# A change to a kernel

A Trainium2 kernel in Tile. Each change is traced through the code before it is run; then its result is given, and at the end why.

## The inputs

From the reference program:

~~~python
D_MODEL = 1024
BATCH = 1
SEQ = 256
DEPTH = 1
CTX_LEN = 256
GRID_W = 64
N_RET_HEADS = 4
RET_QK_DIM = 256
RET_V_DIM = 512
RET_CHUNK = 128
N_MLA_HEADS = 8
MLA_Q_RANK = 384
MLA_KV_RANK = 256
MLA_QK_NOPE = 128
MLA_QK_ROPE = 64
MLA_V_DIM = 128
Q_BLOCK = 128
N_EXPERTS = 32
TOP_K = 4
D_FF_EXPERT = D_MODEL
SWIGLU_LIMIT = 7.0
SWIGLU_ALPHA = 1.702
MOE_BLOCK = 128
ROPE_BASE = 10000.0
EPS = 1e-6
IN_COLS = (2 * N_RET_HEADS * RET_QK_DIM + 2 * N_RET_HEADS * RET_V_DIM
           + MLA_Q_RANK + MLA_KV_RANK + MLA_QK_ROPE + 2 * D_MODEL)
kernel_name = 'hybrid_retention_mla_moe_dit_block'
~~~

The reference program's inputs, by name, type and shape:

~~~text
x: float32 [1, 256, 1024]
c: float32 [1, 1024]
ctx: float32 [1, 256, 1024]
c_ctx: float32 [1024]
norm1_g: float32 [1, 1024]
norm2_g: float32 [1, 1024]
ada_w: float32 [1, 1024, 6144]
ada_b: float32 [1, 6144]
w_in: float32 [1, 1024, 8896]
ret_decay_fwd: float32 [1, 4]
ret_decay_bwd: float32 [1, 4]
mla_q_norm_g: float32 [1, 384]
mla_w_uq: float32 [1, 384, 1536]
mla_kv_norm_g: float32 [1, 256]
mla_w_ukv: float32 [1, 256, 2048]
w_branch_ret: float32 [1, 2048, 1024]
w_branch_mla: float32 [1, 1024, 1024]
w_out: float32 [1, 1024, 1024]
router_w: float32 [1, 1024, 32]
router_b: float32 [1, 32]
exp_w_gu: float32 [1, 32, 1024, 2048]
exp_b_gu: float32 [1, 32, 2048]
exp_w_down: float32 [1, 32, 1024, 1024]
exp_b_down: float32 [1, 32, 1024]
final_norm_g: float32 [1024]
~~~

## The kernel

This version passes the check below. Parts that the changes do not touch are left out, as marked.

~~~python
import math
from contextlib import ExitStack
import numpy as np
import concourse.bass as bass
import concourse.tile as tile
from concourse import mybir
from concourse._compat import with_exitstack
F32 = mybir.dt.float32
F32R = mybir.dt.float32r
BF = mybir.dt.bfloat16
I32 = mybir.dt.int32
AF = mybir.ActivationFunctionType
OP = mybir.AluOpType
AX = mybir.AxisListType
PSUM = bass.MemoryType.PSUM
D = 1024
T = 256
TA = 512
KD = D // 128
RH = 4
MH = 8
E = 32
CAP = 64
EG = 2
NBLK = T // CAP
RINGS = 3, 1, 4, 1
# ... lines 27 to 51 left out
def hybrid_block(ctx: ExitStack, tc: tile.TileContext, A, out, dbg=None):
    nc = tc.nc
    dbg = dbg or {}
    def enter(stack, name, bufs=1, **kw):
        return stack.enter_context(tc.tile_pool(name=name, bufs=bufs, **kw))
# ... lines 57 to 68 left out
    def pt_(shape=(128, 512), name="ps"):
        return psum[0].tile(list(shape), F32, name=name, bufs={"ps": 8 if len(psum) == 1 else 2, "gu": 2, "sum": 1}[name])
# ... lines 71 to 74 left out
    accp = enter(ctx, "accp", side="right")
    firsts = ExitStack()
    first = [enter(firsts, f"first{i}", side="right", reuse_waits="tile") for i in range(2)]
# ... lines 78 to 89 left out
    x0 = sp.tile([128, 4, D], F32, name="x0")
# ... lines 91 to 110 left out
    ident = cst.tile([128, 128], F32, name="ident")
    nc.vector.tensor_scalar(ident, jp, 0.0, None, op0=OP.is_equal)
# ... lines 113 to 116 left out
    one32 = cst.tile([128, E], F32, name="one32")
    nc.vector.memset(one32, 1.0)
    magic = cst.tile([128, 8], I32, name="magic")
    nc.vector.memset(magic, 0x5f3759df)
    slot = cst.tile([128, CAP], F32, name="slot")
    nc.gpsimd.iota(slot, pattern=[[1, CAP]], base=0, channel_multiplier=0,
                   allow_small_or_imprecise_dtypes=True)
    def transpose(dst, src):
        n = src.shape[0]
        nc.tensor.transpose(dst, src, ident[:n, :n])
    def rsqrt(p, ss, n, mul, name="rs_y"):
        v = p.tile([128, n], F32, name="rs_v")
        w = p.tile([128, n], F32, name="rs_w")
        y = p.tile([128, n], F32, name=name)
        t = p.tile([128, n], F32, name="rs_t")
        b = p.tile([128, n], I32, name="rs_b")
        nc.vector.tensor_scalar(v, ss, mul, EPS, op0=OP.mult, op1=OP.add)
        nc.vector.tensor_scalar(b, v.bitcast(I32), 1, None, op0=OP.logical_shift_right)
        nc.vector.tensor_scalar(w, v, -0.5, None, op0=OP.mult)
        nc.vector.tensor_tensor(y.bitcast(I32), magic[:, :n], b, op=OP.subtract)
        for _ in range(3):
            if n > 2:
                nc.vector.tensor_tensor(t, y, y, op=OP.mult)
                nc.vector.tensor_tensor(t, t, w, op=OP.mult)
                nc.vector.scalar_tensor_tensor(y, t, 1.5, y, op0=OP.add, op1=OP.mult)
                continue
            for i in range(n):
                c = slice(i, i + 1)
                nc.vector.scalar_tensor_tensor(t[:, c], y[:, c], w[:, c], y[:, c], op0=OP.mult, op1=OP.mult)
            for i in range(n):
                c = slice(i, i + 1)
                nc.vector.scalar_tensor_tensor(y[:, c], t[:, c], 1.5, y[:, c], op0=OP.add, op1=OP.mult)
        return y
# ... lines 150 to 153 left out
    rp = pt_()
# ... lines 155 to 164 left out
    def gain_cols():
        rp = pt_()
# ... lines 167 to 171 left out
        bp = pt_((128, 4, 16))
        for j in range(4):
            transpose(bp[:, j, 0:12], adab[:, 128 * j:128 * j + 128])
        for h in range(2):
            s = slice(4 * h, 4 * h + 4)
# ... lines 177 to 180 left out
    ada = fk.tile([128, 2, 2048], F32, name="ada")
# ... lines 182 to 184 left out
    def step(fn, spec=None):
        steps.append((spec, fn))
    def run_steps():
# ... lines 188 to 194 left out
        at = [0]
# ... lines 196 to 207 left out
        for spec, fn in steps:
# ... lines 209 to 213 left out
            if fn is None:
                continue
            if spec is None:
# ... lines 217 to 239 left out
    def split(src, n):
        wp.append(wp.pop(0))
        both = wp[-1].tile([128, 2, 1024], F32R, name="ws")
        hi, lo = both[:, 0], both[:, 1]
        nc.scalar.activation(hi[:, :n], src, AF.Copy)
        nc.vector.tensor_tensor(lo[:, :n], src, hi[:, :n].bitcast(F32), op=OP.subtract)
        return hi, lo
    def split_ps(hi, lo, ps):
        nc.scalar.activation(hi, ps, AF.Copy)
        nc.vector.tensor_tensor(lo, ps, hi.bitcast(F32), op=OP.subtract)
    def mm3(ps, a, b, start, stop):
        nc.tensor.matmul(ps, a[0], b[0], start=start, stop=False, skip_group_check=True)
        nc.tensor.matmul(ps, a[0], b[1], start=False, stop=False, skip_group_check=True)
        nc.tensor.matmul(ps, a[1], b[0], start=False, stop=stop, skip_group_check=True)
    B = {}
    def bank(*names, shape=(128, 512)):
        for n in names:
            B[n] = pt_(shape)
    sel = sp.tile([128, 2], F32, name="sel")
    def ada_begin():
        bank("ap0")
        nc.vector.tensor_reduce(sel, ident.rearrange("p (g r) -> p r g", g=4)[:, 0:2], axis=AX.X, op=OP.add)
    early = {}
    def early_tile(n):
        if n % 2 == 0:
            if n // 2 < 2:
                early[n // 2] = first[n // 2].tile([128, 2, 1024], F32, name="w")
            else:
                early[2] = accp.tile([128, 2, 2, D], F32, name="w")[:, 0]
        return early[n // 2][:, n % 2]
    def ada_quarter(q, k2s):
        for k2 in k2s:
            def f(w, k2=k2):
                for k in range(2):
                    kk = 2 * k2 + k
                    g = kk % 4
                    nc.tensor.matmul(B["ap0"][32 * g:32 * g + 32], sT[:, kk], w[:, 512 * k:512 * k + 512],
                                     start=(kk < 4), stop=(kk >= 4), skip_group_check=True)
            step(f, (A["ada_w"][0], 256 * k2, 2, [(256 * q, 256), (1024 + 256 * q, 256)], True,
                     (lambda n=4 * q + k2: early_tile(n)) if 4 * q + k2 < 6 else None))
    def ada_out():
        ap0 = B["ap0"]
        nc.vector.tensor_copy(ada0[:, 0:256], ap0[:, 0:256])
        nc.scalar.activation(ada0[:, 256:512], ap0[:, 256:512], AF.Copy)
    def ada_mod(q):
        ps = pt_((128, 2, 2, 2))
        for c in range(4):
            nc.tensor.matmul(ps[:, c // 2, c % 2], ada0[:, 128 * c:128 * c + 128], sel, start=True, stop=True)
        ks = slice(2 * q, 2 * q + 2)
        g = mod1[:, 0, :, ks]
        nc.vector.tensor_tensor(mod1[:, 1, :, ks], ps[:, 0].rearrange("p k r -> p r k"),
                                bsc[:, 1, None, ks].to_broadcast([128, 2, 2]), op=OP.add)
        nc.vector.tensor_tensor(g, ps[:, 1].rearrange("p k r -> p r k"),
                                g1c[:, None, ks].to_broadcast([128, 2, 2]), op=OP.mult)
        nc.vector.tensor_tensor(g, g, bsc[:, 0, None, ks].to_broadcast([128, 2, 2]), op=OP.add)
    def ada_start():
        nc.gpsimd.memset(ada, 0.0)
        nc.gpsimd.dma_start(ada[0:1].rearrange("o q n -> o (q n)"), A["ada_b"][:, 2048:6144])
    ada_start()
    ada_todo = [(q, k, i) for q in range(2) for k in range(KD) for i in range(2)]
    def more_ada(n):
        for _ in range(n):
            q, k, i = ada_todo.pop(0)
            def f(w, q=q, k=k, i=i):
                a = ada[:, q, 1024 * i:1024 * i + 1024]
# ... lines 305 to 307 left out
    def norm_factors():
        ss = sp.tile([128, 4], F32, name="ss")
        for t in range(4):
            junk = sp.tile([128, D], F32, name="junk")
            nc.scalar.activation(junk, x0[:, t], AF.Square, accum_out=ss[:, t:t + 1])
        return rsqrt(sp, ss, 4, 1.0 / D)
    def norm_rows(r1):
        for t in range(4):
            xt = x0[:, t]
            if t % 2:
                nc.scalar.activation(xt, xt, AF.Copy, scale=r1[:, t:t + 1])
            else:
                nc.vector.tensor_scalar(xt, xt, r1[:, t:t + 1], None, op0=OP.mult)
    def xn_transposes(k2):
        for u in range(2):
            ps = pt_((128, 2, 256))
# ... lines 324 to 328 left out
            if u:
                nc.scalar.activation(dst, ps, AF.Copy)
# ... lines 331 to 334 left out
    def modulate(u, ks):
        for k in ks:
            s = slice(256 * u, 256 * u + 256)
            hf = sp.tile([128, 256], F32, name="hf", bufs=4)
# ... lines 339 to 348 left out
    def block(jobs, k2, ks, hi, lo):
        for k in ks:
            kk = 2 * k2 + k
            for name, cut, t, a, b, first in jobs:
                s = slice(128 * t, 128 * t + 128)
                mm3(cut(B[name]), (hh[:, kk, s], hl[:, kk, s]), (hi[:, k, a:b], lo[:, k, a:b]),
                    start=(kk == 0 and first), stop=(kk == KD - 1))
    def whole(p):
        return p
    def filler(c0, names, done):
        got = {}
        def piece(kk):
            k = kk % 2
            def f(*w):
# ... lines 363 to 367 left out
                for t, n in enumerate(names):
                    s = slice(128 * t, 128 * t + 128)
# ... lines 370 to 378 left out
    def matmul2(names, wname, r0, c0, src, k0, first, last):
        def f(hi, lo):
            ah, al = src()
            for t in range(2):
                s = slice(128 * t, 128 * t + 128)
                for k in range(2):
                    mm3(B[names[t]], (ah[:, k0 + k, s], al[:, k0 + k, s]), (hi[:, k], lo[:, k]),
                        start=(first and k == 0), stop=(last and k == 1))
# ... lines 387 to 436 left out
        step(lambda q=q: block(cq_jobs, q, range(2), *got["cq"]))
# ... lines 438 to 442 left out
        step(lambda q=q: block(kv_jobs, q, range(1), *got["kv"]))
        ada_quarter(q + 1, range(2, 4))
        step(ada_out)
        step(lambda q=q: block(kv_jobs[:2], q, range(1, 2), *got["kv"]))
        step(lambda q=q: begin(q + 1))
        step(lambda q=q: block(kv_jobs[2:], q, range(1, 2), *got["kv"]))
    step(lambda: ahead.__setitem__(0, AHEAD))
    M, R = {}, {}
    def open_mla():
# ... lines 452 to 459 left out
        M["mT"] = [p.tile([128, MH, T], F32R, name="w") for p in first]
# ... lines 461 to 464 left out
        accs = accp.tile([128, 2, 2, D], F32, name="w")
# ... lines 466 to 468 left out
    def t2k(shape):
        turn[0] += 1
        if turn[0] % 6 < 2:
            return M["mp2"].tile(list(shape), F32, name="t2k", bufs=2)
# ... lines 473 to 479 left out
    def cq_norm():
# ... lines 481 to 484 left out
        for t in range(2):
            junk = t2k([128, 512])
            nc.scalar.activation(junk[:, :384], B[PCQ[t]][:, :384], AF.Square, accum_out=sq[:, t:t + 1])
        rq = rsqrt(mp, sq, 2, 1.0 / 384)
# ... lines 489 to 493 left out
    def cq_rows():
        cqh, cql = M["cq"]
        for t in range(2):
            ps = pt_((128, 3, 128))
# ... lines 498 to 500 left out
            nc.vector.tensor_tensor(f, ps, qgc[:, :, None].to_broadcast([128, 3, 128]), op=OP.mult)
            s = slice(128 * t, 128 * t + 128)
            split_ps(cqh[:, :, s], cql[:, :, s], f)
    def ckv_norm():
# ... lines 505 to 507 left out
        for t in range(4):
            junk = t2k([128, 512])
            nc.scalar.activation(junk[:, :256], B[PKV[t]][:, :256], AF.Square, accum_out=sk[:, t:t + 1])
        rk = rsqrt(mp, sk, 4, 1.0 / 256)
        M["n"] = []
        rows = mp.tile([128, 4, 256], F32, name="pth")
        for t in range(4):
# ... lines 515 to 517 left out
            else:
                nc.scalar.activation(n, B[PKV[t]][:, :256], AF.Copy, scale=rk[:, t:t + 1])
# ... lines 520 to 536 left out
    def ckv_rows():
        ckh, ckl = M["ck"]
        for u in range(2):
            ps = pt_((128, 2, 256))
# ... lines 541 to 543 left out
            s = slice(256 * u, 256 * u + 256)
            for k in range(2):
                nc.scalar.activation(ckh[:, k, s], ps[:, k], AF.Copy, scale=kvgc[:, k:k + 1])
                nc.vector.scalar_tensor_tensor(ckl[:, k, s], ps[:, k], kvgc[:, k:k + 1], ckh[:, k, s].bitcast(F32),
                                               op0=OP.mult, op1=OP.subtract)
    def kr_rows():
        ps = pt_()
        for t in range(4):
            transpose(ps[:, 128 * t:128 * t + 128], M["kr"][:, t].rearrange("p a b -> p (a b)"))
        nc.scalar.activation(M["krh"], ps, AF.Copy)
# ... lines 554 to 566 left out
    def q_up(quad, kks):
# ... lines 568 to 581 left out
        for k in kks:
            def f(hi, lo, k=k):
# ... lines 584 to 587 left out
                for p in range(2):
                    for i in range(2):
                        s = slice(192 * (2 * p + i), 192 * (2 * p + i) + 128)
                        mm3(B["pq%d" % p][:, i], (hi[:, 0, s], lo[:, 0, s]), (cqh[:, k], cql[:, k]),
                            start=(i + k == 0), stop=(k == 2))
                for t in range(2):
                    s = slice(128 * t, 128 * t + 128)
# ... lines 595 to 607 left out
    def q_rot(pair):
        ps = pt_((128, 4, 128))
# ... lines 610 to 612 left out
        nc.scalar.activation(qr, ps, AF.Copy)
        nc.vector.tensor_tensor(qr[64:128], ps[64:128], qr[64:128].bitcast(F32), op=OP.subtract)
        M["qr"] = qr
    def kv_up(pair):
        def f(*wkv):
            ckh, ckl = M["ck"]
            kn = []
            for i in range(2):
                pk = pt_()
                for k in range(2):
                    s = slice(256 * i, 256 * i + 128)
# ... lines 624 to 628 left out
            for u in range(2):
                pv = pt_((128, 2, 2, 128))
                for j in range(2):
                    t = 2 * u + j
                    s = slice(128 * t, 128 * t + 128)
# ... lines 634 to 636 left out
                us = slice(2 * u, 2 * u + 2)
# ... lines 638 to 640 left out
    def scores(pair):
        qnh, qnl = M["q", pair]
        M["pe"] = {}
        for t in range(2):
            s = slice(128 * t, 128 * t + 128)
            pss = [pt_(), pt_()]
            for i in range(2):
                mm3(pss[i], (qnh[:, i, s], qnl[:, i, s]), M["kn"][i], start=True, stop=False)
            for i in range(2):
                q = M["qr"][:, 2 * t + i]
                nc.tensor.matmul(pss[i], q, M["krh"], start=False, stop=False, skip_group_check=True)
                nc.tensor.matmul(pss[i], q, M["krl"], start=False, stop=True, skip_group_check=True)
            for i in range(2):
                psc = pss[i]
                st = M["mp2"].tile([128, 4], F32, name="smx", bufs=4)
                nc.vector.tensor_reduce(st[:, 0:1], psc, axis=AX.X, op=OP.max)
                nc.vector.tensor_scalar(st[:, 1:2], st[:, 0:1], -MLA_SCALE, None, op0=OP.mult)
                pe = t2k([128, TA])
                nc.scalar.activation(pe, psc, AF.Exp, bias=st[:, 1:2], scale=MLA_SCALE, accum_out=st[:, 2:3])
# ... lines 660 to 663 left out
    def attend_rows():
        pts = M["pts"] = [[M["mp"].tile([128, 4, 256], F32R, name=n) for n in ("pth", "ptl")],
               [M["mp2"].tile([128, 4, 256], F32R, name="kn") for _ in range(2)]]
        for i in range(2):
            for t in range(2):
                ps = pt_((128, 4, 128))
                for j in range(4):
                    transpose(ps[:, j], M["pe"][t, i][0][:, 128 * j:128 * j + 128])
                s = slice(128 * t, 128 * t + 128)
                split_ps(pts[i][0][:, :, s], pts[i][1][:, :, s], ps)
    def attend(pair):
        mTh, mTl = M["mT"]
        pts = M["pts"]
        for i in range(2):
            head = 2 * pair + i
            po = pt_()
# ... lines 680 to 708 left out
        step(lambda pair=pair: scores(pair))
# ... lines 710 to 719 left out
        step(lambda pair=pair: attend(pair))
# ... lines 721 to 746 left out
    def branch_mla_out(c):
        cs = slice(512 * c, 512 * c + 512)
        for t in range(2):
            a = M["acc"][:, t, cs]
# ... lines 751 to 757 left out
        step(lambda c=c: branch_mla_out(c))
    ret, ret_early = ExitStack(), ExitStack()
    rows_pool = ExitStack()
    def open_ret():
# ... lines 762 to 766 left out
        tabr = first[1].tile([128, 2048], F32, name="w")
# ... lines 768 to 775 left out
        R["ht"] = [htp.tile([128, 4, D], F32R, name=n) for n in ("hth", "htl")]
    def rows_back(ks, alone=False):
        for k in ks:
            for dst, srct in zip(R["ht"], (hh, hl)):
                ps = pt_((128, 4, 128))
                for t in range(4):
                    transpose(ps[:, t], srct[:, k, 128 * t:128 * t + 128].bitcast(F32))
                if srct is hh or alone:
                    nc.scalar.activation(dst[:, :, 128 * k:128 * k + 128], ps, AF.Copy)
                else:
                    nc.vector.tensor_copy(dst[:, :, 128 * k:128 * k + 128], ps)
    def r_rows():
        rh = R["qp"].tile([128, 4, 256], F32R, name="ath")
        rl = R["qp"].tile([128, 4, 256], F32R, name="atl")
        for t in range(2):
            ps = pt_((128, 4, 128))
            for j in range(4):
                transpose(ps[:, j], R["r"][t][:, 128 * j:128 * j + 128])
            s = slice(128 * t, 128 * t + 128)
            split_ps(rh[:, :, s], rl[:, :, s], ps)
        R["rr"] = rh, rl
    def branch(h, c, done, before=None):
# ... lines 798 to 808 left out
    def add_branch(h):
        def f(c, t, dst, ps):
            if h == 0:
                nc.scalar.activation(dst, ps, AF.Copy)
# ... lines 813 to 828 left out
    def rotate():
        R["ra"] = []
        for t in range(2):
# ... lines 832 to 836 left out
            nc.vector.tensor_tensor(ra, f.rearrange("p (q n) -> p q n", q=2),
                                    R["cos"][:, t][:, None].to_broadcast([128, 2, 256]), op=OP.mult)
            for i in range(2):
                nc.vector.tensor_tensor(rb[:, :, :, i], f5[:, :, :, 1 - i],
                                        s4[:, :, i][:, None].to_broadcast([128, 2, 2, 64]), op=OP.mult)
# ... lines 842 to 844 left out
        nc.scalar.activation(kc, B["ck"], AF.Copy)
        R["kc"] = kc
    def qk_rows():
        both = first[0].tile([128, 2, 4, 256], F32R, name="w")
        qkT = [both[:, i] for i in range(2)]
        kcT = [R["qe2"].tile([128, 2, 256], F32R, name=n) for n in ("gth", "gtl")]
        for t in range(2):
            ps = pt_((128, 4, 128))
            for j in range(4):
                transpose(ps[:, j], R["ra"][t].rearrange("p q n -> p (q n)")[:, 128 * j:128 * j + 128])
            s = slice(128 * t, 128 * t + 128)
            split_ps(qkT[0][:, :, s], qkT[1][:, :, s], ps)
        ps = pt_((128, 2, 256))
# ... lines 858 to 862 left out
    def ret_scores():
# ... lines 864 to 866 left out
        for u in range(2):
            pss = pt_((128, 2, 256))
            for j in range(2):
                s = slice(128 * j, 128 * j + 128)
# ... lines 871 to 874 left out
            us = slice(2 * u, 2 * u + 2)
# ... lines 876 to 878 left out
    def against_rows(q):
        ath, atl = R["at"]
        hth, htl = R["ht"]
        pgt = pt_((128, 2, 256))
        for i in range(2):
            ds_ = slice(256 * q + 128 * i, 256 * q + 128 * i + 128)
# ... lines 885 to 893 left out
    def ret_norm(h):
        so = R["qe"].tile([128, 2], F32, name="so")
        for t in range(2):
            junk = R["qe2"].tile([128, 512], F32, name="tg")
            nc.scalar.activation(junk, B[("po0", "po1")[t]], AF.Square, accum_out=so[:, t:t + 1])
        ro = rsqrt(R["qe"], so, 2, 1.0 / 512)
# ... lines 900 to 982 left out
        step(lambda h=h: ret_norm(h))
    def merge(c, t, dst, ps):
        m = M["acc"][:, t, 512 * c:512 * c + 512]
        nc.vector.scalar_tensor_tensor(dst, dst, 1.0, ps, op0=OP.add, op1=OP.mult)
# ... lines 987 to 994 left out
    def add_ring(n, order=None, others=(), **kw):
        new = [enter(ctx, f"ring{len(slots) + i}", reuse_waits="tile", **kw) for i in range(n)] + list(others)
        slots.extend(new[i] for i in order or range(len(new)))
        for _ in new:
            fetch()
    def load_gu(wgu, j):
        w = wtile()
        nc.sync.dma_start(w, wgu[256 * j:256 * j + 256].rearrange("(p r) n -> p (r n)", r=2))
        return w
    def load_down(wdn, j):
        w = wtile()
        nc.sync.dma_start(w, wdn[512 * j:512 * j + 512].rearrange("(p r) n -> p (r n)", r=4))
        return w
    def in_parts(src, j, nr, n):
        w = wtile()
        rows = src[128 * nr * j:128 * nr * j + 128 * nr].rearrange("(p r) n -> p r n", r=nr)
        for r in range(nr):
            nc.sync.dma_start(w[:, n * r:n * r + n], rows[:, r])
        return w
    fetched = []
    todo = [(f, A[name][0, e], i) for e in range(E)
            for f, name, n in ((load_gu, "exp_w_gu", 4), (load_down, "exp_w_down", 2)) for i in range(n)]
    todo[-6:] = [((lambda s, j: in_parts(s, j, 2, 2048)) if f is load_gu else (lambda s, j: in_parts(s, j, 4, 1024)), src, i)
                 for f, src, i in todo[-6:]]
    def fetch():
        f, src, i = todo.pop(0)
        fetched.append(f(src, i))
    def take(f, src, i):
        if src is not None:
            return f(src, i)
        if not fetched:
            fetch()
        return fetched.pop(0)
    nring = [0]
    def wtile():
        r = slots[nring[0] % len(slots)]
        nring[0] += 1
        return r.tile([128, 4096], F32, name="w")
    O = {}
    tmps = ExitStack()
    def open_ring():
        hps.close()
        firsts.close()
        add_ring(RINGS[0], side="right")
    def open_late():
        rows_pool.close()
        late = O["late"] = enter(ctx, "late", side="right", reuse_waits="tile")
        O["x"] = late.tile([128, 2, D], F32, name="x")
        nc.gpsimd.dma_start(O["x"], A["x"].rearrange("o (t p) d -> p (o t) d", p=128))
        O["rw"] = late.tile([128, KD, E], F32, name="ct")
        nc.gpsimd.dma_start(O["rw"].rearrange("p (j r) e -> p j r e", r=2),
                            A["router_w"][0].rearrange("(j p r) e -> p j r e", p=128, r=2))
        O["rbias"] = late.tile([128, E], F32, name="rbias")
# ... lines 1048 to 1053 stand in the diff
        ret_early.close()
        add_ring(RINGS[1], side="right")
        halves.append(enter(ctx, "halves", side="right", reuse_waits="tile"))
        both = halves[0].tile([128, 2, 2, KD // 2, T], F32R, name="w")
        for q in range(2):
            O["m", q] = both[:, q, 0], both[:, q, 1]
    halves = []
    def open_out():
        ret.close()
        dump("merged", M["acc"])
        O["tmp"] = enter(tmps, "tmp", side="right", reuse_waits="tile")
    def gates():
        mod2 = O["mod2"]
        rows = pt_()
        for g, part in enumerate((ada[:, 1, 0:512], ada[:, 1, 512:1024], ada[:, 0, 1024:1536], ada[:, 0, 1536:2048])):
            nc.tensor.matmul(rows[32 * g:32 * g + 32], one32, part, start=True, stop=True)
        row = O["late"].tile([128, 512], F32, name="xg", bufs=3)
        nc.scalar.activation(row, rows, AF.Copy)
        for i in range(2):
            ps = pt_()
            nc.tensor.matmul(ps, one32[:, 0:1].to_broadcast([128, 128]), ada[:, 0, 512 * i:512 * i + 512],
                             start=True, stop=True)
            nc.scalar.activation(O["gate1"][i], ps, AF.Copy)
        ps = pt_()
        for i in range(2):
# ... lines 1079 to 1084 stand in the diff
        for g in range(2):
            nc.vector.scalar_tensor_tensor(mod2[:, 0, 4 * g:4 * g + 4], pc[:, :, g, 0], 1.0, g2c[:, 4 * g:4 * g + 4],
                                           op0=OP.add, op1=OP.mult)
            nc.vector.tensor_copy(mod2[:, 1, 4 * g:4 * g + 4], pc[:, :, 2 + g, 0])
    def router_weights():
        mod2, rw, rbias = O["mod2"], O["rw"], O["rbias"]
        ps = pt_()
        for k in range(KD):
            nc.tensor.matmul(ps[:, :E], mod2[:, 1, k:k + 1].to_broadcast([128, 128]), rw[:, k],
                             start=(k == 0), stop=(k == KD - 1))
        nc.vector.tensor_tensor(rbias, rbias, ps[:, :E], op=OP.add)
        nc.vector.tensor_tensor(rw, rw, mod2[:, 0][:, :, None].to_broadcast([128, KD, E]), op=OP.mult)
    def merged_rows(q):
        mh, ml = O["m", q]
        for k2 in range(2):
            ps = pt_((128, 2, 256))
            for i in range(2):
                k = 4 * q + 2 * k2 + i
                for t in range(2):
                    transpose(ps[:, i, 128 * t:128 * t + 128], M["acc"][:, t, 128 * k:128 * k + 128])
            o = slice(2 * k2, 2 * k2 + 2)
            nc.scalar.activation(mh[:, o], ps, AF.Copy, scale=0.5)
            nc.vector.scalar_tensor_tensor(ml[:, o], ps, 0.5, mh[:, o].bitcast(F32), op0=OP.mult, op1=OP.subtract)
    def w_out(q, c):
        for k2 in range(2 * q, 2 * q + 2):
            matmul2((("y00", "y01"), ("y10", "y11"))[c], "w_out", 256 * k2, 512 * c, lambda: O["m", q],
                    2 * (k2 - 2 * q), k2 == 0, k2 == 3)
    def residual(c):
        x = O["x"]
        cs = slice(512 * c, 512 * c + 512)
        if c == 0:
            O["ty"] = O["late"].tile([128, 512], F32, name="xg", bufs=3)
        for t in range(2):
            ty = O["ty"]
            nc.vector.tensor_tensor(ty, B[("y%d0" % c, "y%d1" % c)[t]], O["gate1"][c], op=OP.mult)
            nc.vector.tensor_tensor(x[:, t, cs], x[:, t, cs], ty, op=OP.add)
    def load_bdn():
        O["bdn"] = O["late"].tile([128, 512], F32, name="xg", bufs=3)
        for h in range(2):
            nc.scalar.dma_start(O["bdn"][64 * h:64 * h + E], A["exp_b_down"][0, :, 512 * h:512 * h + 512])
    def x2_rows(c):
        x, tmp = O["x"], O["tmp"]
        cs = slice(512 * c, 512 * c + 512)
        if c == 0:
            O["s2"] = O["late"].tile([128, 2, 2], F32, name="s2")
            bank("lg", shape=(128, 2, E))
        def square(t):
            junk = tmp.tile([128, 512], F32, name="jk")
            nc.scalar.activation(junk, x[:, t, cs], AF.Square, accum_out=O["s2"][:, t, c:c + 1])
        def turned(t):
            ps = pt_((128, 4, 128))
            for j in range(4):
                transpose(ps[:, j], pairs(x[:, t, cs], 2)[:, j // 2, j % 2])
            dst = O["x2T", c, t] = tmp.tile([128, 4, 128], F32, name="x2T", bufs=4)
            nc.scalar.activation(dst, ps, AF.Copy)
        for t in range(2):
            for f in (square, turned) if c else (turned, square):
                f(t)
            if c:
                router(0, (t,))
    def router(c, ts=range(2)):
        for t in ts:
            for j in range(4):
                nc.tensor.matmul(B["lg"][:, t], O["x2T", c, t][:, j], O["rw"][:, 4 * c + j],
                                 start=(c + t + j == 0), stop=(c == 1 and j == 3), skip_group_check=True)
    step(open_out)
# ... lines 1151 to 1157 stand in the diff
    step(load_bdn)
    matmul2(("y10", "y11"), "w_out", 512, 512, lambda: O["m", 1], 0, False, False)
    step(lambda: x2_rows(0))
    matmul2(("y10", "y11"), "w_out", 768, 512, lambda: O["m", 1], 2, False, True)
    step(lambda: residual(1))
    step(lambda: x2_rows(1))
    step(lambda: bank("spare"))
    keep_clock(CLK[5])
# ... lines 1166 to 1172 stand in the diff
        shp = [128, 2, ne, CAP]
        nc.vector.tensor_tensor(oh[:, :, :ne], pos[:, :, :, None].to_broadcast(shp),
                                slot[:, None, None, :].to_broadcast(shp), op=OP.is_equal)
    s2s = late.tile([128, 2], F32, name="s2s")
    nc.vector.tensor_reduce(s2s, O["s2"], axis=AX.X, op=OP.add)
    r2 = rsqrt(late, s2s, 2, 1.0 / D, "r2")
    lgt = tmp.tile([128, 2, E], F32, name="lgt")
    for t in range(2):
        nc.vector.scalar_tensor_tensor(lgt[:, t], B["lg"][:, t], r2[:, t:t + 1], rbias, op0=OP.mult, op1=OP.add)
    dump("lgt", lgt)
    r2s = late.tile([128, 2, 2], F32R, name="r2s")
    nc.scalar.activation(r2s[:, 0], r2, AF.Copy)
    nc.gpsimd.tensor_tensor(r2s[:, 1], r2, r2s[:, 0].bitcast(F32), op=OP.subtract)
    banks.close()
    psum.insert(0, enter(ctx, "psum2", space=PSUM, reuse_waits="tile"))
    total = pt_((128, 2, D), "sum")
    bank("spare")
    def gu_bias(pick_row):
        g_, u_ = pt_(name="gu"), pt_(name="gu")
        halves = [(g_, 0, 0), (g_, 1, 512), (u_, 0, 1024), (u_, 1, 1536)]
        for ps, h, c in halves:
            nc.tensor.matmul(ps[64 * h:64 * h + 64], pick_row(c // 512).to_broadcast([128, CAP]), bgu,
                             start=True, stop=False, skip_group_check=True)
        return halves
    def row_of(e):
        return lambda q: ident[:, 32 * q + e:32 * q + e + 1]
    begun = [gu_bias(row_of(0))]
    keep_warm(CLK[6])
    m8 = tmp.tile([128, 2, 8], F32, name="m8")
    sel = tmp.tile([128, 2, E], F32, name="sel")
    selb = tmp.tile([128, 2, E], BF, name="selb")
    eq = tmp.tile([128, 2, E], F32, name="eq")
    cum = tmp.tile([128, 2, E], F32, name="cum")
    above = tmp.tile([128, 2], F32, name="above")
    for t in range(2):
        nc.vector.max(m8[:, t], lgt[:, t])
    v4 = m8[:, :, 3:4].to_broadcast([128, 2, E])
    nc.vector.tensor_tensor(sel, lgt, v4, op=OP.is_gt)
    nc.vector.tensor_tensor(eq, lgt, v4, op=OP.is_equal)
    nc.vector.tensor_reduce(above, sel, axis=AX.X, op=OP.add)
    for t in range(2):
        nc.vector.tensor_tensor_scan(cum[:, t], one32, eq[:, t], above[:, t:t + 1], op0=OP.mult, op1=OP.add)
    nc.vector.scalar_tensor_tensor(eq, cum, 4.0, eq, op0=OP.is_le, op1=OP.mult)
    nc.vector.tensor_tensor(selb, sel, eq, op=OP.add)
    pp = pt_((128, 3, E))
    nc.tensor.matmul(pp[:, 0], upper, selb[:, 0], start=True, stop=True)
    nc.tensor.matmul(pp[:, 1], ones, selb[:, 0], start=True, stop=False)
    nc.tensor.matmul(pp[:, 1], upper, selb[:, 1], start=False, stop=True)
    nc.tensor.matmul(pp[:, 2], ones, selb[:, 0], start=True, stop=False)
    nc.tensor.matmul(pp[:, 2], ones, selb[:, 1], start=False, stop=True)
    keep_warm(CLK[7])
    posm = late.tile([128, 2, E], F32, name="posm")
    nc.vector.scalar_tensor_tensor(posm, pp[:, 0:2], 1.0, selb, op0=OP.add, op1=OP.mult)
    nc.vector.tensor_scalar(posm, posm, -1.0, None, op0=OP.add)
    big = late.tile([128, 1], F32, name="big")
    nc.vector.tensor_reduce(big, pp[:, 2], axis=AX.X, op=OP.max)
    bigi = late.tile([128, 1], I32, name="bigi")
    nc.vector.tensor_copy(bigi, big)
    def oh_tile():
        return late.tile([128, 2, EG, CAP], F32R, name="oh", bufs=2)
    oh0 = oh_tile()
    one_hot(oh0, posm[:, :, 0:EG], EG)
    gt1 = late.tile([128, 2, E], F32, name="gate")
    zs = tmp.tile([128, 2], F32, name="zs")
    negm = tmp.tile([128, 2], F32, name="negm")
    ex = tmp.tile([128, 2, E], F32, name="ex")
# ... lines 1239 to 1242 left out
    nc.vector.tensor_reduce(zs, ex, axis=AX.X, op=OP.add)
    nc.vector.reciprocal(zs, zs)
    nc.vector.tensor_tensor(gt1, ex, zs[:, :, None].to_broadcast([128, 2, E]), op=OP.mult)
    dump("gate", gt1)
    tmps.close()
    xp = enter(ctx, "xp", side="right", reuse_waits="tile")
    xp2 = enter(ctx, "xp2", 2, side="right", reuse_waits="tile")
    add_ring(RINGS[3], side="right")
    def slot_scale(oh, ne):
        w = ne * CAP
        ps = pt_()
        for t in range(2):
            for i in range(2):
                nc.tensor.matmul(ps[:, :w], r2s[:, i, t:t + 1].to_broadcast([128, 128]),
                                 oh[:, t, :ne].rearrange("p e s -> p (e s)"), start=(t + i == 0), stop=(t + i == 2))
        rb = xp.tile([128, EG * CAP], F32, name="rb")
        nc.scalar.activation(rb[:, :w], ps[:, :w], AF.Copy)
        return rb
    def gather(oh, rb, xg, k4, ne):
        w = ne * CAP
        ps = pt_((128, 4, EG * CAP))
        for t in range(2):
            rhs = oh[:, t, :ne].rearrange("p e s -> p (e s)").bitcast(F32)
            for i in range(4):
                k = 4 * k4 + i
                nc.tensor.matmul(ps[:, i, :w], pairs(x[:, t], 4)[:, k // 2, k % 2], rhs,
                                 start=(t + i == 0), stop=(t == 1), skip_group_check=True)
        n = xg[:, :, :w]
        nc.vector.tensor_tensor(n, ps[:, :, :w], rb[:, None, :w].to_broadcast([128, 4, w]), op=OP.mult)
        for i in range(4):
            k = 4 * k4 + i
            if i % 2:
                nc.scalar.activation(xg[:, i, :w], xg[:, i, :w], AF.Identity, scale=mod2[:, 0, k:k + 1],
                                     bias=mod2[:, 1, k:k + 1])
            else:
                nc.vector.tensor_scalar(xg[:, i, :w], xg[:, i, :w], mod2[:, 0, k:k + 1], mod2[:, 1, k:k + 1],
                                        op0=OP.mult, op1=OP.add)
    def xg_tile():
        return late.tile([128, 4, EG * CAP], F32, name="xg", bufs=3)
    def slot_rows(oh, i, g):
        ct = late.tile([128, T], F32R, name="ct")
        gs = late.tile([128, 1], F32, name="gs")
        ps = pt_()
        for t in range(2):
            for h in range(2):
                o = oh[:, t, i].bitcast(F32)
                nc.tensor.matmul(ps[64 * h:64 * h + 64, 128 * t:128 * t + 128], o, ident,
                                 start=(t == 0), stop=True, skip_group_check=True)
                nc.tensor.matmul(ps[64 * h:64 * h + 64, T:T + 1], o, g[:, t], start=False, stop=(t == 1),
                                 skip_group_check=True)
# ... lines 1293 to 1304 stand in the diff
        for k in range(KD):
            if mid and k == MID:
                mid()
            if k % 2 == 0:
                w = take(load_gu, wgu, k // 2)
            for ps, h, c in halves:
                c += 2048 * (k % 2)
                nc.tensor.matmul(ps[64 * h:64 * h + 64], xg[k // 4][:, k % 4, sl], w[:, c:c + 512],
                                 start=False, stop=(k == KD - 1), skip_group_check=True)
        ga = xp.tile([128, 512], F32, name="ga")
        up = xp.tile([128, 512], F32, name="up")
        nc.vector.tensor_scalar(ga, g_, LIMIT, None, op0=OP.min)
        nc.scalar.activation(g_, ga, AF.Tanh, scale=0.5 * ALPHA)
        nc.vector.tensor_scalar(up, u_, LIMIT, -LIMIT, op0=OP.min, op1=OP.max)
        nc.vector.scalar_tensor_tensor(up, up, 1.0, ga, op0=OP.add, op1=OP.mult)
        nc.vector.scalar_tensor_tensor(up, g_, 1.0, up, op0=OP.add, op1=OP.mult)
        return up
    def hidden(up, mid=None):
        ps = pt_((128, 4, 128))
        fours = up.rearrange("s (p r) -> s r p", r=4)
        for c in range(4):
            transpose(ps[:, c], fours[:, c])
        if mid:
            mid()
        hT = xp.tile([128, 4, 128], F32, name="ga")
        nc.scalar.activation(hT, ps, AF.Copy, scale=0.5)
        return [hT[:, f % 4, 64 * (f // 4):64 * (f // 4) + 64] for f in range(KD)]
    def down(wdn, up, gs, mid=None):
        hT = hidden(up, mid)
        py = pt_()
        for j in range(2):
            w = take(load_down, wdn, j)
            for r in range(4):
                f = 4 * j + r
                for h in range(2):
# ... lines 1340 to 1346 stand in the diff
            nc.vector.scalar_tensor_tensor(py, py, gs, gate2[:, cs], op0=OP.mult, op1=OP.mult)
            split_ps(hi[:, cs], lo[:, cs], py)
        return hi, lo
    def final_gain():
        row = late.tile([8, 128], F32, name="oh", bufs=2)
        nc.sync.dma_start(row, A["final_norm_g"].rearrange("(r n) -> r n", r=8))
        fg = [pt_(name="gu"), pt_(name="gu")]
        for r in range(8):
            nc.tensor.matmul(fg[r // 4][:, 128 * (r % 4):128 * (r % 4) + 128],
                             ident[0:8, r:r + 1].to_broadcast([8, 128]), row, start=True, stop=True)
        return fg
    oh = oh0
    rb = slot_scale(oh, EG)
    xg = [xg_tile() for _ in range(KD // 4)]
    for k4 in range(KD // 4):
        gather(oh, rb, xg[k4], k4, EG)
    bdn = O["bdn"]
    for h in range(2):
        r = slice(64 * h, 64 * h + E)
        nc.vector.tensor_tensor(bdn[r], bdn[r], gate2[r], op=OP.mult)
    inner.close()
    gT = late.tile([128, T], F32, name="ct")
    gate = xp.tile([128, 2, 4, E], F32, name="ga")
    for i in range(4):
        nc.gpsimd.tensor_copy(gate[:, :, i], gt1)
    def gate_rows():
        ps = pt_()
# ... lines 1374 to 1389 stand in the diff
                ohn = oh_tile()
                one_hot(ohn, posm[:, :, EG * g + EG:EG * g + 2 * EG], EG)
                xgn = []
                rbn = slot_scale(ohn, EG)
        def gather_next():
            if g + 1 < E // EG:
                xgn.append(xg_tile())
                gather(ohn, rbn, xgn[i], i, EG)
        if e:
            gather_next()
        if e + 1 == E:
            break
        ys = down(None, up, gs, lambda: begun.append(gu_bias(row_of(e + 1))))
        pending = (ys, ct)
        if e == 0:
# ... lines 1405 to 1414 stand in the diff
        for f, ps in zip(fg, final_gain()):
            nc.scalar.activation(f, ps, AF.Copy)
        return w[:, :2048].rearrange("p (t n) -> p t n", t=2), fg
    def store(t, h, xf):
        (nc.scalar if t else nc.sync).dma_start(out[0, 128 * t:128 * t + 128, 512 * h:512 * h + 512], xf)
    xf, fg = wide()
# ... lines 1421 to 1454 stand in the diff
        store(1, h, xf[:, 1, hs])
        nc.vector.scalar_tensor_tensor(xf[:, 0, hs], total[:, 0, hs], r3[:, 0:1], fg[h], op0=OP.mult, op1=OP.mult)
        store(0, h, xf[:, 0, hs])
    order.close()
    most = nc.values_load(bigi[0:1, 0:1], min_val=0, max_val=T)
    def overflow(b):
        with tc.If(most > b * CAP):
            with tc.For_i(0, E) as e:
                pc1 = xp2.tile([128, 2, 1], F32, name="pc1")
                gc1 = xp2.tile([128, 2, 1], F32, name="gc1")
                es1 = xp2.tile([128, 4], F32, name="es1")
                nc.vector.tensor_scalar(pc1, posm[:, :, bass.ds(e, 1)], float(-b * CAP), None, op0=OP.add)
                nc.vector.tensor_copy(gc1, gt1[:, :, bass.ds(e, 1)])
                for q in range(4):
                    nc.vector.tensor_copy(es1[:, q:q + 1], ident[:, 32 * q:32 * q + 32][:, bass.ds(e, 1)])
                oh = oh_tile()
                one_hot(oh, pc1, 1)
                rb = slot_scale(oh, 1)
                xg = [xg_tile() for _ in range(KD // 4)]
                for k4 in range(KD // 4):
                    gather(oh, rb, xg[k4], k4, 1)
                ct, gs = slot_rows(oh, 0, gc1)
                up = gate_up(A["exp_w_gu"][0, bass.ds(e, 1)].rearrange("o k n -> (o k) n"), gu_bias(lambda q: es1[:, q:q + 1]), xg, 0)
                ys = down(A["exp_w_down"][0, bass.ds(e, 1)].rearrange("o k n -> (o k) n"), up, gs)
                combine(ys, ct)
# ... lines 1480 to 1491 stand in the diff
                        hs = slice(512 * h, 512 * h + 512)
                        nc.vector.scalar_tensor_tensor(xf[:, t, hs], total[:, t, hs], r3[:, t:t + 1], fg[h],
                                                       op0=OP.mult, op1=OP.mult)
                        store(t, h, xf[:, t, hs])
    overflow(1)
_INS = ['x', 'c', 'ctx', 'c_ctx', 'norm1_g', 'norm2_g', 'ada_w', 'ada_b', 'w_in', 'ret_decay_fwd', 'ret_decay_bwd',
        'mla_q_norm_g', 'mla_w_uq', 'mla_kv_norm_g', 'mla_w_ukv', 'w_branch_ret', 'w_branch_mla', 'w_out',
        'router_w', 'router_b', 'exp_w_gu', 'exp_b_gu', 'exp_w_down', 'exp_b_down', 'final_norm_g']
def kernel(**inputs):
    import concourse.bacc as _bacc
    from concourse.bass_utils import run_bass_kernel_spmd as _run
    nc = _bacc.Bacc("TRN2", target_bir_lowering=False, num_devices=1)
    arrays, aps = {}, {}
    for name in _INS + ["tables"]:
        a = rope_tables() if name == "tables" else np.ascontiguousarray(inputs[name])
        arrays[f"in_{name}_dram"] = a
        aps[name] = nc.dram_tensor(f"in_{name}_dram", a.shape, mybir.dt.from_np(a.dtype), kind="ExternalInput").ap()
    out = nc.dram_tensor("out_0_dram", (1, T, D), F32, kind="ExternalOutput").ap()
    with tile.TileContext(nc) as tc:
        hybrid_block(tc, aps, out)
    r = _run(nc, [arrays], core_ids=[0])
    return r.results[0]["out_0_dram"]
~~~

## The check

Each version is built for the chip and then run in the instruction-level simulator with its race detector on. The run must end, and the outputs must be finite and agree with the reference within bounds. A version can fail by a data race, a semaphore race, a deadlock, NaN or inf, wrong values, a read of memory that it has not written, or a refusal by the build. The simulator fills memory that was never written with NaN and refuses most reads of bytes that still belong to an earlier tile. Tile gives a tile its slot at its first write; tiles of one tag take their slots in the order in which the code first writes them, while other ready work may be reordered; a deadlock over slots is found when the kernel is built. The race detector takes semaphore waits and drains, with what follows from them, as order. Queue order serves between TensorE's matmuls and transposes, except in the row-tile case below; on another engine it does not order a compute instruction's write after an earlier compute instruction's read, whatever the distance. It also counts as data races, when nothing orders them, two engines on one PSUM bank and 32-partition quadrant, reads included; two matmuls from different row tiles of one tiling mode into one bank and quadrant; and two Pool instructions in which different Q7 cores both read or both write the same 16 partitions, the cores being counted from each operand's start partition. A wait on an engine's compute instruction covers its earlier compute instructions. Most reads of SBUF or PSUM bytes last written under another tensor's name are refused, padding included.

## Change 1, to the kernel above

~~~diff
--- before.py
+++ after.py
@@ -1048,6 +1048,7 @@
         src = A["router_b"]
         nc.gpsimd.dma_start(O["rbias"], bass.AP(tensor=src.tensor, offset=src.offset, ap=[[0, 128], [1, E]]))
         O["gate2"] = late.tile([128, 512], F32, name="gate2")
+        O["gate2l"] = late.tile([128, 512], F32, name="gate2l")
         O["mod2"] = late.tile([128, 2, KD], F32, name="mod2")
         O["gate1"] = [late.tile([128, 512], F32, name="xg", bufs=3) for _ in range(2)]
     def close_early():
@@ -1079,6 +1080,12 @@
             nc.tensor.matmul(ps[64 * i:64 * i + 64], one32[:, 0:1].to_broadcast([128, 64]),
                              ada[:, 1, 1024 + 512 * i:1536 + 512 * i], start=True, stop=True)
         nc.scalar.activation(O["gate2"], ps, AF.Copy)
+        ps = pt_((128, 2, 256))
+        for i in range(2):
+            nc.tensor.matmul(ps[64 * i:64 * i + 64], one32[:, 0:1].to_broadcast([128, 64]),
+                             ada[:, 1, 1024:2048].rearrange("p (c i j) -> p c i j", c=2, i=2)[:, :, i],
+                             start=True, stop=True)
+        nc.scalar.activation(O["gate2l"], ps.rearrange("p c j -> p (c j)"), AF.Copy)
         pc = pt_((128, 4, 4, 32))
         for c in range(4):
             transpose(pc[:, c].rearrange("p a b -> p (a b)"), pairs(row, 2)[:, c // 2, c % 2])
@@ -1151,7 +1158,6 @@
     step(lambda: bank("y00", "y01", "y10", "y11"))
     w_out(0, 0)
     step(lambda: merged_rows(1))
-    step(lambda: add_ring(0, None, (accp,)))
     w_out(0, 1)
     w_out(1, 0)
     step(lambda: residual(0))
@@ -1166,7 +1172,7 @@
     step(lambda: router(1))
     run_steps()
     front.close()
-    add_ring(RINGS[2], (0, 2, 1, 3, 4), halves)
+    add_ring(RINGS[2], (0, 4, 2, 1, 3, 5), (accp, *halves))
     late, tmp, x, gate2, mod2, rw, rbias = (O[n] for n in ("late", "tmp", "x", "gate2", "mod2", "rw", "rbias"))
     dump("x2", x)
     def one_hot(oh, pos, ne):
@@ -1293,12 +1299,12 @@
         nc.scalar.activation(ct, ps[:, :T], AF.Copy)
         nc.vector.tensor_copy(gs, ps[:, T:T + 1])
         return ct, gs
-    def combine(ys, ct, n=CAP):
+    def combine(ys, ct, n=CAP, first=False):
         for t in range(2):
             for part in ys:
                 for h in range(2):
                     nc.tensor.matmul(total[:, t, 512 * h:512 * h + 512], ct[64 * h:64 * h + n, 128 * t:128 * t + 128],
-                                     part[64 * h:64 * h + n], start=False, stop=(part is ys[-1]), skip_group_check=True)
+                                     part[64 * h:64 * h + n], start=first, stop=(part is ys[-1]), skip_group_check=True)
     def gate_up(wgu, halves, xg, i, mid=None):
         sl = slice(CAP * i, CAP * i + CAP)
         g_, u_ = halves[0][0], halves[2][0]
@@ -1340,7 +1346,7 @@
                     nc.tensor.matmul(py[64 * h:64 * h + 64], hT[f], w[:, 1024 * r + 512 * h:1024 * r + 512 * h + 512],
                                      start=(f == 0), stop=(f == KD - 1))
         return weigh(((slice(0, 512), py),), gs)
-    def weigh(pys, gs):
+    def weigh(pys, gs, gate2=gate2):
         lo = xp.tile([128, 512], F32R, name="ga")
         hi = xp.tile([128, 512], F32R, name="up")
         for cs, py in pys:
@@ -1374,16 +1380,17 @@
         for t in range(2):
             transpose(ps[:, 128 * t:128 * t + 128], gate[:, t].rearrange("p a s -> p (a s)"))
         nc.scalar.activation(gT, ps[:, :T], AF.Copy)
-        for t in range(2):
-            for h in range(2):
-                hs = slice(512 * h, 512 * h + 512)
-                nc.tensor.matmul(total[:, t, hs], ident, x[:, t, hs], start=True, stop=False, skip_group_check=True)
+    def add_tokens(t, h):
+        hs = slice(512 * h, 512 * h + 512)
+        nc.tensor.matmul(total[:, t, hs], ident, x[:, t, hs], start=False, stop=True, skip_group_check=True)
     for e in range(E):
         g, i = divmod(e, EG)
         up = gate_up(None, begun.pop(), xg, i,
                      (lambda: combine(*pending)) if e else gate_rows)
+        if E - 8 <= e < E - 4:
+            add_tokens(*divmod(e - E + 8, 2))
         if e == 0:
-            combine((bdn,), gT, E)
+            combine((bdn,), gT, E, True)
         ct, gs = slot_rows(oh, i, gt1[:, :, e:e + 1])
         if i == 0:
             if g + 1 < E // EG:
@@ -1405,10 +1412,20 @@
             gather_next()
         if i == EG - 1 and g + 1 < E // EG:
             oh, xg = ohn, xgn
-    def last_factor(s3):
+    s3 = late.tile([128, 2], F32, name="s3")
+    bn = late.tile([128, 2, 6], F32, name="bn")
+    def square(c):
+        cs = slice(512 * c, 512 * c + 512)
+        junk = late.tile([128, 512], F32, name="xg", bufs=3)
+        nc.scalar.activation(junk, total[:, 0, cs], AF.Square, accum_out=s3[:, c:c + 1])
+        nc.vector.bn_stats(bn[:, c], total[:, 1, cs])
+    def last_factor():
+        mv = late.tile([128, 2], F32, name="mv")
         s3s = late.tile([128, 2], F32, name="s3s")
-        nc.vector.tensor_reduce(s3s, s3, axis=AX.X, op=OP.add)
-        return rsqrt(late, s3s, 2, 1.0 / D)
+        nc.vector.bn_aggr(mv, bn.rearrange("p c n -> p (c n)"))
+        nc.vector.scalar_tensor_tensor(s3s[:, 1:2], mv[:, 0:1], mv[:, 0:1], mv[:, 1:2], op0=OP.mult, op1=OP.add)
+        nc.vector.tensor_scalar(s3s[:, 0:1], s3[:, 0:1], s3[:, 1:2], 1.0 / D, op0=OP.add, op1=OP.mult)
+        return rsqrt(late, s3s, 2, 1.0)
     def wide():
         w = wtile()
         fg = [w[:, 2048 + 512 * h:2560 + 512 * h] for h in range(2)]
@@ -1421,34 +1438,32 @@
     bank("spare")
     keep_warm(CLK[8])
     hT = hidden(up, lambda: keep_warm(CLK[9]))
-    s3 = late.tile([128, 2, 2], F32, name="s3")
     def add_product(c):
         cs = slice(256 * c, 256 * c + 256)
         for t in range(2):
-            a = total[:, t].rearrange("p (h n) -> p h n", h=2)[:, :, cs]
             for part in ys:
                 for h in range(2):
-                    nc.tensor.matmul(a[:, h], ct[64 * h:64 * h + 64, 128 * t:128 * t + 128],
+                    o = 512 * c + 256 * h
+                    nc.tensor.matmul(total[:, t, o:o + 256], ct[64 * h:64 * h + 64, 128 * t:128 * t + 128],
                                      part[64 * h:64 * h + 64, cs], start=False, stop=(part is ys[1]),
                                      skip_group_check=True)
-            junk = late.tile([128, 2, 256], F32, name="xg", bufs=3)
-            nc.scalar.activation(junk, a, AF.Square, accum_out=s3[:, t, c:c + 1])
+        square(c)
     pys = [pt_((128, 256)) for _ in range(2)]
     for j in range(2):
         w = take(load_down, None, j)
         for f in range(4 * j, 4 * j + 4):
             for c in range(2):
                 for h in range(2):
-                    o = 1024 * (f % 4) + 512 * h + 256 * c
+                    o = 1024 * (f % 4) + 512 * c + 256 * h
                     nc.tensor.matmul(pys[c][64 * h:64 * h + 64], hT[f], w[:, o:o + 256],
                                      start=(f == 0), stop=(f == KD - 1))
-    ys = weigh([(slice(256 * c, 256 * c + 256), pys[c]) for c in range(2)], gs)
+    ys = weigh([(slice(256 * c, 256 * c + 256), pys[c]) for c in range(2)], gs, O["gate2l"])
     for c in range(2):
         add_product(c)
     for h in range(2):
         hs = slice(512 * h, 512 * h + 512)
         nc.vector.tensor_tensor(xf[:, 1, hs], total[:, 1, hs], fg[h], op=OP.mult)
-    r3 = last_factor(s3)
+    r3 = last_factor()
     for h in range(2):
         hs = slice(512 * h, 512 * h + 512)
         nc.scalar.activation(xf[:, 1, hs], xf[:, 1, hs], AF.Copy, scale=r3[:, 1:2])
@@ -1480,12 +1495,9 @@
             if b + 1 < NBLK:
                 overflow(b + 1)
             if b == 1:
-                s3 = late.tile([128, 2, 2], F32, name="s3")
-                for t in range(2):
-                    for h in range(2):
-                        junk = late.tile([128, 512], F32, name="xg", bufs=3)
-                        nc.scalar.activation(junk, total[:, t, 512 * h:512 * h + 512], AF.Square, accum_out=s3[:, t, h:h + 1])
-                r3 = last_factor(s3)
+                for c in range(2):
+                    square(c)
+                r3 = last_factor()
                 xf, fg = wide()
                 for t in range(2):
                     for h in range(2):
~~~

### Trace

1. Hunks in order.
- H1: new tile `gate2l` [128,512] F32 in `late`, 2 KiB per partition.
- H2: new `ps` tile (128,2,256), two matmuls from a strided view of `ada`, ScalarE copy into `gate2l`.
- H3, H4: `accp` joins the weight ring after `front.close()`, at position 1 of the order (0,4,2,1,3,5).
- H5: `combine` gains `first`, passed as `start`.
- H6: `weigh` takes the gate tile as an argument.
- H7: the `ident @ x` matmuls into `total` leave `gate_rows` and run at e = 24..27 with `start=False`; the bias `combine` at e = 0 gets `start=True`.
- H8: new `s3` [128,2], `bn`, `square`, `last_factor` with `bn_stats` and `bn_aggr`.
- H9: the last expert writes `total` at `512*c + 256*h`, reads weights at the same offsets, and uses `gate2l`.
- H10: the overflow branch calls `square` and `last_factor`.

2. H2, values. `(c i j)` with c=2, i=2 gives j=256. Matmul i reads ada columns 1024 + 512c + 256i + j and writes partitions 64i..64i+63, 512 fp32 columns, one bank. The two writes lie in different quadrants, both K=128. So `gate2l[64h.., 256c+j]` holds the gate of output column 512c+256h+j. `pys[c][64h..]` now holds columns `512*c + 256*h`..+255, and `weigh` reads `gate2[:, cs]` with cs = 256c..256c+255. For c=1, h=0 both mean columns 512..767; the layouts agree. `ada` is read in the same function as the old `gate2` matmuls, and `gate2l` is written whole before `weigh`.

3. H3/H4. `new` = [ring a, b, c, d, accp, halves[0]]: RINGS[2] = 4 plus two others is six, and the order is a permutation of 0..5. Six fetches run here against 1 + 5 before, so `todo` is consumed in the same order. Is `accp` free? Its `w` tile holds `M["acc"]`, last read in `merged_rows(1)`, which lies before this point. The pools' total space depends on lines left out; the growth is about 2 KiB plus small tiles.

4. H5/H7, start flags. `total` is (128,2,1024) fp32: 8 KiB per partition, four banks, bank index 2t+h for `total[:, t, 512h:512h+512]`. At e = 0, `gate_up` runs `gate_rows` as `mid`, which writes `gT`; then `combine((bdn,), gT, E, True)` has one part, so each of the four banks receives exactly one `start=True` matmul over 128 partitions and 512 columns. Does anything write `total` earlier? `combine(*pending)` first runs at e = 1. `add_tokens` takes divmod(0..3, 2): e=24 gives (0,0), e=25 (0,1), e=26 (1,0), e=27 (1,1). All bits are set by then, so each adds x once. `stop=True` mid-group changes nothing on the chip: the Trainium skill, PSUM — Partial Sum Buffer, says the last-matmul flag has no observable effect on hardware. The sum is complete.

5. Row tiles in `combine`. `ct[64*h:64*h+n]` starts at partition 0 for h=0 and 64 for h=1, so these are two row tiles, K=64 (K=32 for the bias). h=0 goes to bank 2t and h=1 to bank 2t+1: each bank sees one row tile per tiling mode. `add_tokens` is a K=128 matmul, another mode, as it was next to these matmuls before the change. No two row tiles of one mode meet in a bank here.

6. H9, `add_product` by hand. Before: `a[:, h]` with `cs` wrote columns 512h+256c, so bank 2t+h; row tile h owned its bank. After: `o = 512 * c + 256 * h`, and the output is `total[:, t, o:o + 256]`.
- c=0, t=0, part hi: h=0 writes columns 0..255 from rows 0..63; h=1 writes columns 256..511 from rows 64..127. Bytes 0..1023 and 1024..2047: both bank 0.
- The same for part lo, then t=1 in bank 2.
- c=1: h=0 writes 512..767, h=1 writes 768..1023, both bank 1 for t=0 and bank 3 for t=1.
Each output spans 128 partitions (`128*t:128*t+128` columns of `ct`), so all four quadrants are shared. Both matmuls are 64-row, 128-column tiles: one tiling mode, row positions 0 and 64.

7. Does anything order the pair? They are consecutive TensorE instructions in the inner `for h` loop, on one tile `total`, at disjoint columns. No other engine's instruction stands between them, and both depend only on `ct` and on `hi`/`lo`, which `split_ps` writes over all 128 partitions in one instruction each, so the wait of the h=0 matmul already covers the h=1 matmul. Two TensorE instructions on one tile get queue order only, and the check does not take queue order across row tiles. The Trainium skill, PSUM — Partial Sum Buffer, says different row tiles may not access one bank at the same time, that software must synchronise them, and that such a pair was measured to raise the collision error. The pair at c=0, t=0, part hi is therefore a bank conflict, on every schedule, on the main path that every input reaches.

8. The down matmuls `pys[c][64*h:64*h+64]` use `hT[f]` from partition 0 with K=128 and differ in column tile only; `w[:, o:o+256]` reaches at most 3072+512+256+256 = 4096, the tile's width. In bounds, no conflict.

9. H8, `square(c)`. ScalarE reads `total[:, 0, cs]`, bank c; VectorE reads `total[:, 1, cs]`, bank 2+c. These are different banks. The matmuls of `add_product(1)` write banks 1 and 3 while `square(0)` reads 0 and 2. The later `tensor_tensor` on `total[:, 1, hs]` is VectorE again, and the VectorE read of `total[:, 0, hs]` waits on `r3`, which follows both squares through `s3`. `bn_stats` has one PSUM input of 512 elements and a 6-wide output; on its operand limits the Trainium skill does not say, so a refusal at build stays possible.

10. `last_factor`. `s3s[:,1]` = mean·mean + variance = mean of squares over 1024 columns (two chunks of 512); `s3s[:,0]` = (s3[0]+s3[1])/D. `rsqrt(..., 1.0)` then adds EPS, equal to the old 1/D scaling. `s3` and `bn` are fully written by c = 0, 1 before the read; `mv` is written by `bn_aggr` first. Pointer scalars are fp32 and start at partition 0.

11. H10. `s3` and `bn` are allocated once outside the `If` and rewritten inside by `square`, so no second tile of those tags needs a slot. `mv` and `s3s` take new tiles after the earlier ones are read. This branch comes after step 6 in any case.

12. Weighing. Values, flags and layouts check out in steps 2, 4, 8 and 10. A build refusal over space or the `bn_*` operands is possible but rests on nothing printed. The conflict of steps 6 and 7 is certain from the printed lines: two 64-row tiles write one bank and its quadrants of `total` with only queue order between them. The forecast is that the build passes and the race detector stops at the first h=0/h=1 pair in `add_product(0)`.

Verdict before the run: it fails with a data race (chance of passing: 7 in 100).

### Result

The version failed with a data race.

~~~text
PsumBankConflict: PSUM bank conflict (core 0): PE WRITE(sum_5286) and the earlier PE WRITE(sum_5286) both use PSUM bank 0, partitions 0-31, and nothing orders them: the earlier instruction is PE instruction #5877 and engine PE is only synchronized with PE instructions through #5874. PSUM collision: two Tensor Engine matmuls from different row tiles (stationary operands at SBUF partitions 0 and 64, tiling mode 64x128) write the same PSUM bank quadrant (partitions 0-127 and 0-127) without ordering. The PE array runs different row tiles of one tiling mode concurrently; on trn2 this is NRT error 1004 (PSUM_COLLISION) at 4 or more fp32 columns per matmul and silently wrong sums at 1-2 columns.
Prior Instruction I-9482 :  PE Matmult wait:S[Activation_49]>=556 out=[dt.float32@sum_5286_set:[[2048, 128], [1, 256]]] in=[dt.float32r@up_9475_set:[[512, 64], [1, 256]], dt.float32r@ct_9360_set:[[256, 64], [1, 128]]] start_tensor_calc=False stop_tensor_calc=False tile_size=(64, 128) tile_position=(0, 0) 
Current Instruction I-9483 :  PE Matmult out=[dt.float32@sum_5286_set+256:[[2048, 128], [1, 256]]] in=[dt.float32r@up_9475_set+32768:[[512, 64], [1, 256]], dt.float32r@ct_9360_set+16384:[[256, 64], [1, 128]]] start_tensor_calc=False stop_tensor_calc=False tile_size=(64, 128) tile_position=(64, 0) 
~~~

## Trying a fix

Steps 6 and 7 found it: I-9482 and I-9483 are the h=0 and h=1 matmuls of `add_product(0)`, positions (0, 0) and (64, 0) in mode (64, 128), `sum_5286` offsets 0 and 256, bank 0. Masked copies of `ct` supply K=128 operands, hence one row tile.

~~~diff
--- before.py
+++ after.py
@@ -1439,4 +1439,9 @@
     keep_warm(CLK[8])
     hT = hidden(up, lambda: keep_warm(CLK[9]))
+    lone = late.tile([128, 2, T], F32R, name="xg", bufs=3)
+    for c in range(2):
+        r = slice(64 * c, 64 * c + 64)
+        for h in range(2):
+            nc.scalar.activation(lone[r, h], ct[r].bitcast(F32), AF.Copy, scale=float(c == h))
     def add_product(c):
         cs = slice(256 * c, 256 * c + 256)
@@ -1445,6 +1450,6 @@
                 for h in range(2):
                     o = 512 * c + 256 * h
-                    nc.tensor.matmul(total[:, t, o:o + 256], ct[64 * h:64 * h + 64, 128 * t:128 * t + 128],
-                                     part[64 * h:64 * h + 64, cs], start=False, stop=(part is ys[1]),
+                    nc.tensor.matmul(total[:, t, o:o + 256], lone[:, h, 128 * t:128 * t + 128],
+                                     part[:, cs], start=False, stop=(part is ys[1]),
                                      skip_group_check=True)
         square(c)
~~~

All 128 rows of `lone`, `hi` and `lo` are written and finite; the zeroed half adds nothing, so each column block keeps its sum and queue order serves. `lone` takes 2 KiB in the existing `xg` tag, whose slots are free after the last `gate_up`, so no space is added. The remaining risks are the first use of `bn_stats` and `bn_aggr`, and a second fault behind the first, possibly in the overflow branch. Chance of passing: 82 in 100.

The patched version passed the check.

The pass confirms that one K=128 tile closes the conflict, and bears out the `gate2l` layout and the `bn_stats` arithmetic, neither isolated by its own run; the patched version was not run on a chip. The patch cures the fault and keeps the change's aims. It gives up the overlap of the two row tiles and adds four ScalarE copies. `combine` needs no mending: its row tiles use different banks. That the overflow branch ran is not shown.

## Why change 1 failed

The rule that decides the case is the one that step 7 takes from the PSUM page: different row tiles of the array may not access one PSUM bank at the same time, and software has to order them. Before the change, `a[:, h]` protected these lines by giving each row tile its own bank. A chip would meet the fault too: that page reports error 1004 from 4 fp32 columns per matmul upward, and these have 256.

The trace in hindsight. Steps 6 and 7 decided it, and the first pair that they name is the one reported. The results settle doubts of steps 3, 9 and 12: the build accepted the space and the `bn_stats` and `bn_aggr` operands. Step 3 rested on left-out lines for the last use of `accp`; step 6 assumed that `total` starts on a bank boundary, which the message bears out. The failing version stopped before its outputs were compared; the patched version keeps `gate2l` and its outputs agreed, which supports steps 2 and 10.

To carry over. When a change moves the PSUM output columns of matmuls whose operands start at different partitions (0 and 64 here), recompute the 2 KiB bank of each output and check that no two row tiles of one tiling mode share a bank and quadrant with only queue order between them.
